# Residual trunk of SwiGLU feed-forwards, convolution, attention and gated mixing

A Trainium2 kernel in raw Bass, and a series of changes to it. Each change is traced through the code, then its result is given.

The kernel runs a list of phases over one sequence held in SBUF as `x`: gated pairs, residual projections, query/key and value projections, attention and a merge. Weights arrive by DMA into four `raw` slots; the scalar engine makes the high half and the vector engine the low half, and the tensor engine forms each product from three matmuls. The mixer's `A_GATE` phase yields gated tiles in `a_in`, which a causal convolution consumes tap by tap: the vector engine takes `DVE_TILES`, while the scalar and GpSimd engines share `ACT_TILES`. These taps are spread over the gate, query/key and attention steps by lists such as `TAPS_A` and `TAPS_QK`. SBUF areas and PSUM banks are reused by hand, so counted semaphores such as `unit_done`, `pair_out`, `conv_done`, `fan_ready` and `qk_scaled` order their reuse across engines.

## The inputs

The reference program's inputs, by name, type and shape:

~~~text
x: float32 [1, 512, 1024]
ffn1_norm: float32 [2, 1024]
ffn1_w_gate: float32 [2, 1024, 2816]
ffn1_w_up: float32 [2, 1024, 2816]
ffn1_w_down: float32 [2, 2816, 1024]
mix_norm: float32 [2, 1024]
ffn2_norm: float32 [2, 1024]
ffn2_w_gate: float32 [2, 1024, 2816]
ffn2_w_up: float32 [2, 1024, 2816]
ffn2_w_down: float32 [2, 2816, 1024]
ev_w_in: float32 [1, 1024, 2568]
ev_b_f: float32 [1, 8]
ev_conv_w: float32 [1, 31, 512]
ev_conv_b: float32 [1, 512]
ev_conv_norm: float32 [1, 512]
ev_q_norm: float32 [1, 64]
ev_k_norm: float32 [1, 64]
ev_w_out: float32 [1, 1024, 1024]
od_w_in: float32 [1, 1024, 3072]
od_conv_w: float32 [1, 3, 1024]
od_w_out: float32 [1, 1024, 1024]
~~~

## The kernel

This version passes the check below. Parts that the changes do not touch are left out, as marked.

~~~python
import math
from contextlib import ExitStack
import concourse.bass as bass
from concourse import mybir
P = 128
BANKS = 8
EPS = 1e-6
MASKED = -1.0e30
class Phase:
    def __init__(self, kind, units, row_tiles, **more):
        self.kind, self.units, self.row_tiles = kind, units, row_tiles
        self.groups = units // 4
        self.norm = more.get("norm")
        self.next_norm = more.get("next_norm")
        self.gate = more.get("gate")
        self.source = more.get("source")
        self.weights = more.get("weights")
        self.factor = more.get("factor", 1.0)
        self.next = None
def plan(phases):
    unit = pair = gate_act = h = 0
    for n, ph in enumerate(phases):
# ... lines 23 to 33 left out
def trunk(nc, t_in, out):
    f32, f32r = mybir.dt.float32, mybir.dt.float32r
    ACT, ALU, AX = mybir.ActivationFunctionType, mybir.AluOpType, mybir.AxisListType
    x_in = t_in["x"]
    _, S, D = x_in.shape
    FF = t_in["ffn1_w_gate"].shape[2]
    CONV = t_in["ev_conv_w"].shape[2]
    TAPS = t_in["ev_conv_w"].shape[1]
    TAPS_C = t_in["od_conv_w"].shape[1]
    HEADS = t_in["ev_b_f"].shape[1]
    HD = t_in["ev_q_norm"].shape[1]
    ATT = HEADS * HD
    KD, KF, TB = D // P, FF // P, S // P
    CB, AB = CONV // P, ATT // P
    HALF = KF // 2
    QK = 2 * AB
    w = {k: v[0] if v.shape[0] == 1 else v for k, v in t_in.items() if k.startswith(("ev_w", "od_w"))}
    def swiglu(name, layer, norm, next_norm):
        return [
            Phase("pair", 2 * KF, KD, norm=norm, gate="silu",
                  weights=(t_in[name + "_w_gate"][layer], 0, t_in[name + "_w_up"][layer], 0)),
            Phase("resid", 2 * KD, HALF, next_norm=next_norm, source="h", factor=0.5,
                  weights=t_in[name + "_w_down"][layer]),
        ]
# ... lines 58 to 71 left out
    A_GATE, VP, A_OUT = phases[2], phases[4], phases[5]
    LAST = phases[-1]
    base = -(-nc.sbuf_base // 64) * 64
    end = [base]
    def room(nbytes):
        at = end[0]
        end[0] += -(-nbytes // 32) * 32
        return at
    def at(name, shape, dt, offset):
        return nc.alloc_sbuf_tensor_at(name, shape, dt, offset=offset)
    def own(name, shape, dt=f32):
        return at(name, shape, dt, room(4 * math.prod(shape[1:])))
    ROW = 4 * S
    SLOT = P * HALF
    x = own("x", [P, KD, S])
    XG = room(2 * KD * ROW)
    xg_hi, xg_lo = at("xg_hi", [P, KD, S], f32r, XG), at("xg_lo", [P, KD, S], f32r, XG + KD * ROW)
    H = room(2 * KF * ROW)
# ... lines 90 to 93 left out
    GATE, ACTED, SCALED, HID = room(2 * ROW), room(2 * ROW), room(ROW), room(ROW)
# ... lines 95 to 101 left out
    WIDE = 2 * P
    ident, ones = own("ident", [P, P]), own("ones", [P, P])
    ident_r, mask_r = own("ident_r", [P, P], f32r), own("mask_r", [P, P + WIDE], f32r)
    GAINS = 6 * KD
    GAIN_COL = [(n % 3 * 2 + n // 3) * KD for n in range(6)]
    FIRST = 2 * KD
    V_CB, V_CN, V_OD = GAINS, GAINS + CB, GAINS + 2 * CB
    V_Q = V_OD + TAPS_C * KD
    NVEC = V_Q + 2
# ... lines 111 to 127 left out
    VAT = H + 4 * AB * ROW
    v_hi, v_lo = at("v_hi", [P, TB, ATT], f32r, VAT), at("v_lo", [P, TB, ATT], f32r, VAT + TB * ATT * 4)
    wf_hi, wf_lo = at("wf_hi", [P, KD, P], f32r, VAT), at("wf_lo", [P, KD, P], f32r, VAT + KD * P * 4)
    CAT = VAT + 2 * TB * ATT * 4
# ... lines 132 to 134 left out
    AIN = CAT + 2 * KD * ROW
# ... lines 136 to 142 left out
    NORM_AT = H + (AB + 2) * ROW
# ... lines 144 to 151 left out
    NPROD = 4
# ... lines 153 to 157 left out
    HALF_ROWS = [TB, TB // 2]
    PT = [XG + 2 * sum(HALF_ROWS) * WIDE * 4 * par for par in range(2)]
# ... lines 160 to 163 left out
    NPR = 8
    PROBS_B = PT[1] + 2 * sum(HALF_ROWS) * WIDE * 4
# ... lines 166 to 174 left out
    DVE_TILES, ACT_TILES = [0, 2], [1, 3]
    TAPS_A, TAPS_QK = [0, 4, 3, 4, 4, 4, 4, 4], [2, 2, 4, 2, 4, 1, 4, 4]
    assert sum(TAPS_A) + sum(TAPS_QK[:2]) == TAPS
    TAPS_T = 1
    ACT_TAPS_A, ACT_TAPS_QK, ACT_TAPS_V, ACT_TAPS_T = [3, 3, 4, 3], [2, 3, 4, 4, 4, 4, 4, 4], [4, 4, 4], 2
    assert sum(ACT_TAPS_A) + sum(ACT_TAPS_QK) + sum(ACT_TAPS_V) + 4 * ACT_TAPS_T == TAPS * len(ACT_TILES)
    HEAD_ORDER = [half * AB + j for j in range(AB) for half in range(2)]
    CUM_AT = 6
    V_FANS = [(1, 2), (2, 1), (3, 1)]
    Q_ORDER = [TB - 1, TB - 2, 1, 0]
    TILES = HEADS * TB
    PAIRS = TILES // 2
    CHUNKS = PAIRS // 2
    INV_AT, TURN_AT, PT_AT, PV_AT, OUT_AT = 1, 2, 3, 5, 8
    STEPS = TB * (AB - 1) + OUT_AT + 2
    NEXT_SPLIT = (12, 14)
    def every(t, offset, period, count):
        n = (t - offset) // period
        return n if t >= offset and (t - offset) % period == 0 and n < count else None
    def tile_of(i):
        return 2 * (i // (2 * TB)) + i % 2, Q_ORDER[i // 2 % TB]
    def probs(i, n):
        return (probs_a, probs_b)[i // 4 % 2][:, i % 4, 0:n]
    A_SQ, A_SUM = [4, 6, 8, 14], PAIRS
    assert sorted(Q_ORDER) == list(range(TB))
    MERGE_AT = (STEPS - 4, STEPS - 3)
    SILU_AT = [(0, 2), (0, 3), (1, 0), (1, 1)]
    SRC = {"h": (h_hi, h_lo), "y": (y_hi, y_lo)}
    def raws(ap):
        return ap.bitcast(f32)
    with ExitStack() as ctx:
        bank = [ctx.enter_context(nc.psum_tensor(f"bank{i}", [P, S], f32)) for i in range(BANKS)]
        def sem(name):
            return ctx.enter_context(nc.semaphore(name))
# ... lines 209 to 224 left out
            sem("gate_scaled"), sem("gate_acted"), sem("gate_ready"), sem("pair_out"))
        hhi_ready, hlo_ready = sem("hhi_ready"), sem("hlo_ready")
        step = sem("step")
        wf_cleared, wfhi_ready, wflo_ready, f_done = (
            sem("wf_cleared"), sem("wfhi_ready"), sem("wflo_ready"), sem("f_done"))
        col_done, col_ready = sem("col_done"), sem("col_ready")
        lf_abs, lf_exp, lf_log, cum_ready = (
            sem("lf_abs"), sem("lf_exp"), sem("lf_log"), sem("cum_ready"))
        cum_cleared, cumhi_ready, cumlo_ready = sem("cum_cleared"), sem("cumhi_ready"), sem("cumlo_ready")
        a_rstd, v_done = sem("a_rstd"), sem("v_done")
        inv_ready, probs_ready = sem("inv_ready"), sem("probs_ready")
        pt_cleared = sem("pt_cleared")
        fan_ready, rsel_ready, rsel_step = sem("fan_ready"), sem("rsel_ready"), sem("rsel_step")
        qk_out, qk_sq, qk_sum = sem("qk_out"), sem("qk_sq"), sem("qk_sum")
        qk_mean, qk_root, qk_rstd, qk_fanned = sem("qk_mean"), sem("qk_root"), sem("qk_rstd"), sem("qk_fanned")
        qk_scaled, qkhi_ready, qklo_ready = sem("qk_scaled"), sem("qkhi_ready"), sem("qklo_ready")
        vhi_ready, vlo_ready = sem("vhi_ready"), sem("vlo_ready")
        scores_done, max_ready, exp_done = sem("scores_done"), sem("max_ready"), sem("exp_done")
        probs_turned, pthi_ready, ptlo_ready, pv_done = (
# ... lines 244 to 254 left out
        def out_unit(g, u):
            return g % 2 * 4 + u, CB if g < 2 else 0
        def unit_view(ph, tensor, slot):
            if ph.kind == "v":
                return tensor[:, slot, 0:2 * ATT].rearrange("p (k n) -> p k n", k=2)
            return tensor[:, slot, 0:ph.row_tiles * P].rearrange("p (k n) -> p k n", k=ph.row_tiles)
        @block.sync
        def _(sp):
            def load(ph, g, u):
# ... lines 264 to 285 left out
                else:
                    sp.wait_ge(wlo_ready, g * 4 + (ph.unit0 + u - 3))
                sp.dma_start(unit_view(ph, raw, u), src).then_inc(w_arrived[u], 16)
            def load_vectors():
                for n, name in enumerate(("mix_norm", "ffn2_norm")):
# ... lines 291 to 308 left out
            QD = D // len(x_arrived)
# ... lines 310 to 330 left out
        def _(pool):
# ... lines 332 to 335 left out
            pool.affine_select(out=ident[:, :], in_=ident[:, :], compare_op=ALU.not_equal, fill=1.0, base=0,
                               pattern=[[-1, P]], channel_multiplier=1).then_inc(consts_ready, 1)
            pool.memset(head_sel[:, :, :], 0.0).then_inc(sel_ready, 1)
            pool.wait_ge(sel_ready, 1)
# ... lines 340 to 346 left out
            pool.affine_select(out=mask_r[:, P:2 * P], in_=raws(mask_r[:, P:2 * P]), compare_op=ALU.is_ge,
                               fill=MASKED, base=0, pattern=[[-1, P]], channel_multiplier=1).then_inc(sel_ready, 1)
            def add_squares(norm):
                if norm:
                    pool.wait_ge(ssq_done, norm)
                    pool.memset(sq_sum[:, :], 0.0).then_inc(sq_cleared, 1)
                pool.wait_ge(sq_cleared, norm + 1)
                with pool.Fori(0, KD // 2) as g:
                    for half in range(2):
                        pool.wait_ge(sq_ready, g * 2 + (KD * norm + half + 1))
                        pool.tensor_tensor(sq_sum[:, :], sq_sum[:, :], sq[:, half, :], ALU.add)\
                            .then_inc(sq_added, 1)
                        pool.wait_ge(sq_added, g * 2 + (KD * norm + half + 1))
            pool_taps = [0]
            def add_taps(n):
                for m in range(pool_taps[0], min(pool_taps[0] + n, TAPS * len(ACT_TILES))):
                    b, shift = ACT_TILES[m // TAPS], m % TAPS
                    if shift == 0:
                        continue
                    p = m - m // TAPS - 1
                    pool.wait_ge(tap_made, m + 1)
                    if p:
                        pool.wait_ge(tap_added, p)
                    pool.tensor_tensor(conv[:, b, shift:S], conv[:, b, shift:S], tap_prod[:, p % NPROD, 0:S - shift],
                                       ALU.add).then_inc(tap_added, 1)
                pool_taps[0] += n
            def build_fan(n):
                pool.memset(head_fan[n][:, :, :], 0.0).then_inc(fan_ready, 1)
                pool.wait_ge(fan_ready, 3 * n + 1)
                for half in range(2):
                    view = head_fan[n][:, half::2, :].rearrange("r j (a c) -> r j a c", a=2)
                    pool.affine_select(out=view, in_=view, compare_op=ALU.not_equal, fill=1.0,
                                       base=-2 * (half * AB + n * AB // 2),
                                       pattern=[[-2, AB // 2], [-1, 2], [0, HD]], channel_multiplier=1)\
                        .then_inc(fan_ready, 1)
                pool.wait_ge(fan_ready, 3 * n + 3)
            def gates(ph):
                pool.wait_ge(rstd_ready, ph.norm + 1)
                n = ph.units // 2
                def one(f, par):
                    src = gate if ph.gate == "none" else acted
                    if ph.gate == "none":
                        pool.wait_ge(gate_scaled, f + (ph.pair0 + 1))
                    else:
                        pool.wait_ge(gate_acted, f + (ph.act0 + 1))
                    if not isinstance(f, int) or ph.pair0 + f > 0:
                        pool.wait_ge(pair_out, f + ph.pair0)
                    pool.tensor_tensor(scaled[:, :], src[:, par, :], rstd[:, :], ALU.mult).then_inc(gate_ready, 1)
                one(0, 0)
                one(1, 1)
                if ph is A_GATE:
                    for f in range(2, n):
                        one(f, f % 2)
                        add_taps(ACT_TAPS_A[2 * f - 4])
                        add_taps(ACT_TAPS_A[2 * f - 3])
                else:
                    with pool.Fori(1, n // 2) as g:
                        for par in range(2):
                            one(g * 2 + par, par)
            for ph in phases:
# ... lines 407 to 412 left out
                if ph.kind == "pair":
                    gates(ph)
                if ph.kind == "single":
                    with pool.Fori(0, KD) as f:
                        pool.wait_ge(conv3_done, f + 1)
                        tile = c_out[:, bass.ds(f, 1), :]
                        pool.tensor_tensor(tile, tile, rstd[:, :].unsqueeze(1), ALU.mult).then_inc(y_gated, 1)
                if ph is A_GATE:
                    pool.wait_ge(pair_out, ph.pair0 + CB)
                    build_fan(0)
                    pool.wait_ge(rstd_ready, 2)
                    pool.wait_ge(gate_acted, ph.act0 + CB)
                    pool.memset(raws(row_sel[:, :, :]), 0.0).then_inc(rsel_step, 1)
                    for n, off in enumerate(range(0, P, 32)):
                        pool.wait_ge(rsel_step, n + 1)
                        done = rsel_ready if off == P - 32 else rsel_step
                        pool.affine_select(out=row_sel[:, :, :], in_=raws(row_sel[:, :, :]), compare_op=ALU.not_equal,
                                           fill=1.0, base=-off, pattern=[[-1, HEADS], [0, P]],
                                           channel_multiplier=1).then_inc(done, 1)
                    for n in range(QK):
                        add_taps(ACT_TAPS_QK[n])
                        if n == 3:
                            pool.wait_ge(conv_done, 1)
                            build_fan(1)
                        if n == CUM_AT - 1:
                            pool.memset(raws(cum_r[:, :]), 0.0).then_inc(cum_cleared, 1)
                            pool.memset(raws(ncum_r[:, :]), 0.0).then_inc(cum_cleared, 1)
                if ph is VP:
                    add_taps(sum(ACT_TAPS_V))
                    pool.wait_ge(unit_done, ph.unit0 + ph.units)
                    for par in range(2):
                        for pt in (pt_hi[par], pt_lo[par]):
                            for c in range(2):
                                pool.memset(raws(pt[c][:, HALF_ROWS[c] - 1, 0:P]), 0.0).then_inc(pt_cleared, 1)
                    pool.wait_ge(ssq_done, 2)
                    for t in range(STEPS):
# ... lines 449 to 456 left out
                        if t in A_SQ[1:]:
# ... lines 458 to 462 left out
                            pool.tensor_tensor(sq_sum[:, :], first, sq[:, b % 2, :], ALU.add).then_inc(a_added, 1)
                    pool.wait_ge(a_rstd, 1)
                    for b in range(CB):
                        pool.tensor_tensor(conv[:, b, :], conv[:, b, :], rstd[:, :], ALU.mult).then_inc(a_scaled, 1)
# ... lines 467 to 471 left out
        def _(act):
            act.dma_start(first_rows[:, :], t_in["ffn1_norm"].rearrange("l (k p) -> (l k) p", p=P))\
                .then_inc(first_arrived, 16)
            def split_hi(ph, g, u):
# ... lines 476 to 485 left out
                else:
                    act.wait_ge(w_arrived[u % 4], g * 16 + 16 * (i // 4 + 1))
                    act.wait_ge(unit_done, g * 4 + (i - 1))
                act.activation(w_hi[:, u % 2, 0:n], raw[:, u % 4, 0:n], ACT.Copy).then_inc(whi_ready, 1)
            def new_x(j, half, norm):
                act.wait_ge(x_new, j + (KD * norm + 1))
                if not isinstance(j, int) or KD * norm + j >= 2:
                    act.wait_ge(sq_added, j + (KD * norm - 1))
                one = bass.ds(j, 1)
                act.activation(xg_hi[:, one, :], x[:, one, :], ACT.Copy, scale=vec[:, bass.ds(j + GAIN_COL[norm], 1)])\
                    .then_inc(xhi_ready, 1)
                act.activation(sq[:, half:half + 1, :], x[:, one, :], ACT.Square).then_inc(sq_ready, 1)
            def norm_root(ready, n, mean, out_root, done):
                act.wait_ge(ready, n)
                act.activation(out_root, mean, ACT.Sqrt).then_inc(done, 1)
            def pair(ph):
                def group(g):
                    first = isinstance(g, int) and g == 0
                    for u in range(4):
# ... lines 505 to 509 left out
                        if ph is A_GATE and first and u == 3:
                            act.wait_ge(wf_arrived, 32)
                            act.wait_ge(wf_cleared, 2)
                            act.activation(wf_hi[:, :, 0:HEADS], wf_raw[:, :, :], ACT.Copy).then_inc(wfhi_ready, 1)
                        if first and u == 0:
                            norm_root(mean_ready, ph.norm + 1, mean_sq[:, :], root[:, :], root_ready)
                            split_hi(ph, g, 3)
                        if u % 2 == 0 and ph.gate != "none":
                            func = ACT.Silu if ph.gate == "silu" else ACT.Sigmoid
                            act.wait_ge(gate_scaled, f + (ph.pair0 + 1))
                            if not first:
                                act.wait_ge(gate_ready, f + (ph.pair0 - 1))
                            act.activation(acted[:, par, :], gate[:, par, :], func).then_inc(gate_acted, 1)
                        if ph is A_GATE and not first:
                            conv_taps(ACT_TAPS_A[u])
                        if u % 2 == 1 and ph.gate == "silu":
                            act.wait_ge(pair_out, f + (ph.pair0 + 1))
                            act.activation(h_hi[:, bass.ds(f, 1), :], hid[:, :], ACT.Copy).then_inc(hhi_ready, 1)
                run_groups(ph, group)
# ... lines 529 to 576 left out
            def conv_taps(n):
                for m in range(act_taps[0], min(act_taps[0] + n, TAPS * len(ACT_TILES))):
                    b, shift = ACT_TILES[m // TAPS], m % TAPS
                    k = TAPS - 1 - shift
                    wk = conv_w[:, k * CB + b:k * CB + b + 1]
                    if shift == 0:
                        act.wait_ge(pair_out, A_GATE.pair0 + b + 1)
                        act.activation(conv[:, b, :], a_in[:, b, :], ACT.Identity, scale=wk,
                                       bias=vec[:, V_CB + b:V_CB + b + 1]).then_inc(tap_made, 1)
                        continue
                    p = m - m // TAPS - 1
                    if p >= NPROD:
                        act.wait_ge(tap_added, p - NPROD + 1)
                    act.activation(tap_prod[:, p % NPROD, 0:S - shift], a_in[:, b, 0:S - shift], ACT.Copy,
                                   scale=wk).then_inc(tap_made, 1)
                act_taps[0] += n
            def qk_high(n):
                t = HEAD_ORDER[n]
                dst = q_hi if t < AB else k_hi
                act.wait_ge(qk_scaled, n + 1)
                act.activation(dst[:, t % AB, :], qk_nrm[:, n % 2, :], ACT.Copy,
                               scale=qk_gain[:, t // AB:t // AB + 1]).then_inc(qkhi_ready, 1)
            def norm_squares(b, n):
                if n >= 2:
                    act.wait_ge(a_added, n - 1)
                act.activation(sq[:, n % 2, :], conv[:, b, :], ACT.Square).then_inc(a_sq, 1)
            def conv_silu(b):
                act.wait_ge(a_scaled, b + 1)
                act.activation(a_act[b][:, :], conv[:, b, :], ACT.Silu,
                               scale=vec[:, V_CN + b:V_CN + b + 1]).then_inc(a_acted, 1)
                act.wait_ge(a_acted, b + 1)
                act.activation(cat_hi[:, b, :], a_act[b][:, :], ACT.Copy).then_inc(ahi_ready, 1)
            def attention(ph):
                for t in range(STEPS):
# ... lines 611 to 619 left out
                    if 0 <= t - PT_AT < PAIRS:
                        for i in (2 * (t - PT_AT), 2 * (t - PT_AT) + 1):
# ... lines 622 to 626 left out
                            act.activation(pt_hi[par][chunk % 2][:, 0:qb + 1, c0:c0 + P],
                                           bank[4 + par][:, 0:(qb + 1) * P].rearrange("p (k q) -> p k q", q=P),
                                           ACT.Copy).then_inc(pthi_ready, 1)
                    if t < PAIRS:
                        for i in (2 * t, 2 * t + 1):
# ... lines 632 to 641 left out
                    if t in A_SQ:
                        n = A_SQ.index(t)
                        if n < 2:
                            act.wait_ge(conv_done, 1)
                            act.wait_ge(tap_added, (TAPS - 1) * n)
                        elif n == 2:
                            act.wait_ge(tap_added, (TAPS - 1) * 2)
                        else:
                            act.wait_ge(conv_done, 2)
                        norm_squares((0, 1, 3, 2)[n], n)
                    if t == A_SUM + 1:
                        norm_root(am_ready, 1, a_mean[:, :], a_root[:, :], ar_ready)
            act.wait_ge(consts_ready, 3)
            act.activation(ident_r[:, :], ident[:, :], ACT.Copy).then_inc(identr_ready, 1)
            act.wait_ge(first_ready, 1)
            new_x(0, 0, 0)
# ... lines 658 to 663 left out
            for ph in phases:
# ... lines 665 to 670 left out
                elif ph.kind == "single":
                    for i in range(ph.units):
                        split_hi(ph, i // 4, i % 4 + 2)
                        act.wait_ge(y_out, i + 1)
                        act.activation(y_hi[:, i, :], hid[:, :], ACT.Copy).then_inc(yhi_ready, 1)
                elif ph.kind == "qk":
                    act.wait_ge(vec_ready, 2)
                    act.activation(qk_gain[:, 0:1], vec[:, V_Q:V_Q + 1], ACT.Copy, scale=1.0 / math.sqrt(HD))\
                        .then_inc(qgain_ready, 1)
                    act.activation(qk_gain[:, 1:2], vec[:, V_Q + 1:V_Q + 2], ACT.Copy).then_inc(qgain_ready, 1)
                    for i in range(ph.units):
                        if i == AB + 1:
                            norm_root(qk_mean, 1, h_mean[:, :], h_root[:, :], qk_root)
                        split_hi(ph, i // 4, i % 4 + 2)
                        act.wait_ge(qk_out, i + 1)
                        if i >= 4:
                            act.wait_ge(qk_sum, i - 3)
                        act.activation(qk_sq_at[i % 4], qk_raw[:, i, :], ACT.Square).then_inc(qk_sq, 1)
                        if i == 1:
                            act.wait_ge(lf_abs, 1)
                            act.activation(lf[2][:, :], lf[1][:, :], ACT.Exp, scale=-1.0).then_inc(lf_exp, 1)
                            act.wait_ge(lf_exp, 1)
                            act.activation(lf[3][:, :], lf[2][:, :], ACT.Ln, bias=1.0).then_inc(lf_log, 1)
                        if i == CUM_AT:
                            act.wait_ge(cum_ready, 1)
                            act.wait_ge(cum_cleared, 2)
                            for r in range(0, P, HD):
                                act.activation(cum_r[r:r + HEADS, :], cum[:, :], ACT.Copy).then_inc(cumhi_ready, 1)
                                act.activation(ncum_r[r:r + HEADS, :], cum[:, :], ACT.Copy, scale=-1.0)\
                                    .then_inc(cumhi_ready, 1)
                        conv_taps(ACT_TAPS_QK[i])
                elif ph.kind == "v":
# ... lines 703 to 715 left out
                    for tb in range(TB):
                        if tb < TB - 1:
                            act.wait_ge(v_done, tb + 1)
                        else:
                            act.wait_ge(unit_done, ph.unit0 + ph.units)
# ... lines 721 to 724 left out
        def _(dve):
            links = [0]
            def link(instruction):
                links[0] += 1
                instruction.then_inc(step, 1)
                dve.wait_ge(step, links[0])
            def run_groups(ph, group):
                group(0)
                if ph.groups > 2:
                    with dve.Fori(1, ph.groups - 1) as g:
                        group(g)
                if ph.groups > 1:
                    group(ph.groups - 1)
            def split_lo(ph, g, u):
                if u >= 4 and isinstance(g, int) and g == ph.groups - 1:
                    ph, g, u = ph.next, 0, u - 4
                    if ph is None:
                        return
                n = ph.row_tiles * P
                dve.wait_ge(whi_ready, g * 4 + (ph.unit0 + u + 1))
                dve.tensor_tensor(w_lo[:, u % 2, 0:n], raw[:, u % 4, 0:n], raws(w_hi[:, u % 2, 0:n]), ALU.subtract)\
                    .then_inc(wlo_ready, 1)
            def xg_low(j, norm):
                dve.wait_ge(xhi_ready, j + (KD * norm + 1))
                one = bass.ds(j, 1)
                dve.scalar_tensor_tensor(xg_lo[:, one, :], x[:, one, :], vec[:, bass.ds(j + GAIN_COL[norm], 1)],
                                         raws(xg_hi[:, one, :]), ALU.mult, ALU.subtract).then_inc(xlo_ready, 1)
            def invert(mean, rough_, corr_, out_):
                link(dve.tensor_tensor(corr_, rough_, rough_, ALU.mult))
                link(dve.scalar_tensor_tensor(corr_, corr_, -0.5, mean, ALU.mult, ALU.mult))
                return dve.scalar_tensor_tensor(out_, corr_, 1.5, rough_, ALU.add, ALU.mult)
            tap_order = [(b, n) for b in DVE_TILES for n in range(TAPS)]
            taps, tap_step = [0], {}
            def conv_taps(n):
                for b, shift in tap_order[taps[0]:taps[0] + n]:
                    k = TAPS - 1 - shift
                    wk = conv_w[:, k * CB + b:k * CB + b + 1]
                    src = a_in[:, b, :]
                    if shift == 0:
                        dve.wait_ge(pair_out, A_GATE.pair0 + b + 1)
                        op = dve.tensor_scalar(conv[:, b, :], src, wk, vec[:, V_CB + b:V_CB + b + 1],
                                               ALU.mult, ALU.add)
                    else:
                        dve.wait_ge(step, tap_step[b])
                        op = dve.scalar_tensor_tensor(conv[:, b, shift:S], src[:, 0:S - shift], wk,
                                                      conv[:, b, shift:S], ALU.mult, ALU.add)
                    if k == 0:
                        op.then_inc(conv_done, 1)
                    else:
                        links[0] += 1
                        op.then_inc(step, 1)
                        tap_step[b] = links[0]
                taps[0] += n
            def pair(ph):
                def group(g):
                    first = isinstance(g, int) and g == 0
                    for u in range(4):
# ... lines 782 to 789 left out
                            split_lo(ph, g, 4)
                        if first and u == 3 and ph is phases[0]:
                            dve.wait_ge(vec_turned, 2)
                            dve.tensor_copy(vec[:, FIRST:NVEC], bank[7][:, 0:NVEC - FIRST]).then_inc(vec_ready, 1)
                            dve.tensor_copy(conv_w[:, :], bank[7][:, P:P + TAPS * CB]).then_inc(vec_ready, 1)
                        if first and u == 0:
                            dve.wait_ge(ssq_done, ph.norm + 1)
                            dve.tensor_scalar(mean_sq[:, :], bank[6][:, :], 1.0 / D, EPS, ALU.mult, ALU.add)\
                                .then_inc(mean_ready, 1)
                            dve.wait_ge(root_ready, ph.norm + 1)
                            link(dve.reciprocal(rough[:, :], root[:, :]))
                            split_lo(ph, g, 3)
                            invert(mean_sq[:, :], rough[:, :], corr[:, :], rstd[:, :]).then_inc(rstd_ready, 1)
                            dve.wait_ge(rstd_ready, ph.norm + 1)
                        dve.wait_ge(unit_done, g * 4 + (ph.unit0 + u + 1))
                        if u % 2 == 0:
                            dve.tensor_tensor(gate[:, half, :], bank[u][:, :], rstd[:, :], ALU.mult)\
                                .then_inc(gate_scaled, 1)
                            if ph is A_GATE:
                                conv_taps(TAPS_A[4 * g + u])
                            continue
                        dve.wait_ge(gate_ready, f + (ph.pair0 + 1))
                        if ph.gate == "silu":
                            dve.tensor_tensor(hid[:, :], bank[u][:, :], scaled[:, :], ALU.mult).then_inc(pair_out, 1)
                            dve.wait_ge(hhi_ready, f + (ph.h0 + 1))
                            one = bass.ds(f, 1)
                            dve.tensor_tensor(h_lo[:, one, :], hid[:, :].unsqueeze(1), raws(h_hi[:, one, :]),
                                              ALU.subtract).then_inc(hlo_ready, 1)
                        elif ph.gate == "sigmoid":
                            dve.tensor_tensor(a_in[:, f, :], bank[u][:, :], scaled[:, :], ALU.mult).then_inc(pair_out, 1)
                            conv_taps(TAPS_A[4 * g + u])
                        else:
                            c1, o1 = c_in[:, bass.ds(f, 1), :], c_out[:, bass.ds(f, 1), :]
                            dve.tensor_tensor(c1, bank[u][:, :].unsqueeze(1), scaled[:, :].unsqueeze(1), ALU.mult)\
                                .then_inc(pair_out, 1)
                            dve.wait_ge(pair_out, f + (ph.pair0 + 1))
                            for s in range(TAPS_C):
                                wk = vec[:, bass.ds(f + (V_OD + (TAPS_C - 1 - s) * KD), 1)]
                                if s == 0:
# ... lines 829 to 875 left out
            def qk_low(n):
                t = HEAD_ORDER[n]
                lo, hi = (q_lo, q_hi) if t < AB else (k_lo, k_hi)
                dve.wait_ge(qk_fanned, n + 1)
                fanned = bank[(4 if n < AB else 6) + n % 2]
                dve.tensor_tensor(qk_nrm[:, n % 2, :], qk_raw[:, n, :], fanned[:, :], ALU.mult)\
                    .then_inc(qk_scaled, 1)
                dve.wait_ge(qkhi_ready, n + 1)
                dve.scalar_tensor_tensor(lo[:, t % AB, :], qk_nrm[:, n % 2, :], qk_gain[:, t // AB:t // AB + 1],
                                         raws(hi[:, t % AB, :]), ALU.mult, ALU.subtract).then_inc(qklo_ready, 1)
            heads = slice(0, 2 * HEADS)
            def head_mean(n):
                dve.wait_ge(qk_sum, AB * n)
                dve.tensor_scalar(h_mean[:, :], bank[6][heads, :], 1.0 / HD, EPS, ALU.mult, ALU.add)\
                    .then_inc(qk_mean, 1)
            def head_rough(n):
                dve.wait_ge(qk_root, n)
                link(dve.reciprocal(h_rough[:, :], h_root[:, :]))
            def head_invert(n):
                invert(h_mean[:, :], h_rough[:, :], h_corr[:, :], head_rstd[n - 1][:, :]).then_inc(qk_rstd, 1)
            def conv_norm(t):
                if t == A_SUM + 1:
                    dve.wait_ge(a_sum, 1)
                    dve.tensor_scalar(a_mean[:, :], bank[3][:, :], 1.0 / CONV, EPS, ALU.mult, ALU.add)\
                        .then_inc(am_ready, 1)
                if t in (A_SUM + 2, A_SUM + 3):
                    dve.wait_ge(ar_ready, 1)
                    for half in range(2):
                        n = (t - A_SUM - 2) * 2 + half
                        part = slice(n * P, (n + 1) * P)
                        link(dve.reciprocal(a_rough[:, part], a_root[:, part]))
                if t == A_SUM + 4:
                    link(dve.tensor_tensor(a_corr[:, :], a_rough[:, :], a_rough[:, :], ALU.mult))
                    link(dve.scalar_tensor_tensor(a_corr[:, :], a_corr[:, :], -0.5, a_mean[:, :], ALU.mult, ALU.mult))
                    dve.scalar_tensor_tensor(rstd[:, :], a_corr[:, :], 1.5, a_rough[:, :], ALU.add, ALU.mult)\
                        .then_inc(a_rstd, 1)
            def attention(ph):
                head_mean(2)
# ... lines 914 to 919 left out
                qk_low(3)
                dve.wait_ge(cumhi_ready, 2 * (P // HD))
                for r in range(32, P, HD):
                    dve.tensor_tensor(cum_r[r:r + HEADS, :], cum[:, :], raws(cum_r[0:HEADS, :]), ALU.subtract)\
# ... lines 924 to 932 left out
                for t in range(STEPS):
                    if 0 <= t - INV_AT < PAIRS:
                        cols = slice(2 * (t - INV_AT), 2 * (t - INV_AT) + 2)
                        dve.wait_ge(exp_done, 2 * (t - INV_AT) + 2)
                        dve.reciprocal(row_inv[:, cols], row_sum[:, cols]).then_inc(inv_ready, 1)
                    if t < PAIRS:
                        for i in (2 * t, 2 * t + 1):
# ... lines 940 to 943 left out
                    for par in range(2):
                        j = every(t, OUT_AT + par, TB, AB)
                        if j is not None:
                            p0 = par * HD
                            dve.wait_ge(ohi_ready, 2 * j + par + 1)
                            dve.tensor_tensor(cat_lo[p0:p0 + HD, CB + j, :], bank[6 + par][p0:p0 + HD, :],
                                              raws(cat_hi[p0:p0 + HD, CB + j, :]), ALU.subtract).then_inc(olo_ready, 1)
                    if 0 <= t - PT_AT < PAIRS:
                        for i in (2 * (t - PT_AT), 2 * (t - PT_AT) + 1):
                            qb, par, c = tile_of(i)[1], i % 2, i // 4 % 2
                            dve.wait_ge(pthi_ready, i + 1)
                            dst = (slice(None), slice(0, qb + 1), slice(qb % 2 * P, (qb % 2 + 1) * P))
                            dve.tensor_tensor(pt_lo[par][c][dst],
                                              bank[4 + par][:, 0:(qb + 1) * P].rearrange("p (k q) -> p k q", q=P),
                                              raws(pt_hi[par][c][dst]), ALU.subtract).then_inc(ptlo_ready, 1)
                    if QK - 3 + t < QK:
                        qk_low(QK - 3 + t)
                    conv_taps(TAPS_T)
                    conv_norm(t)
                    if t in NEXT_SPLIT:
                        split_lo(ph, 0, 4 + NEXT_SPLIT.index(t))
            dve.wait_ge(first_turned, 1)
            dve.tensor_copy(vec[:, 0:FIRST], bank[7][:, 0:FIRST]).then_inc(first_ready, 1)
            for j in range(KD + 1):
                if j < KD:
                    dve.wait_ge(x_turned, j + 1)
                    dve.tensor_copy(x[:, j, :], bank[4 + j % 2][:, :]).then_inc(x_new, 1)
# ... lines 971 to 1025 left out
        def _(pe):
            def product(dst, a, b, start, stop):
                pe.matmul(dst, a[0], b[0], start=start, stop=False)
                pe.matmul(dst, a[0], b[1], start=False, stop=False)
                return pe.matmul(dst, a[1], b[0], start=False, stop=stop)
            def weights(ph, u):
                return [unit_view(ph, t, u % 2) for t in (w_hi, w_lo)]
            def run_groups(ph, group):
                peeled = 2 if ph is LAST else 1
                for g in range(min(peeled, ph.groups)):
                    group(g)
                if ph.groups > peeled:
                    with pe.Fori(peeled, ph.groups) as g:
                        group(g)
            def projection(ph, g, u, wait_x=False, before=None):
                if before is None:
                    pe.wait_ge(wlo_ready, g * 4 + (ph.unit0 + u + 1))
# ... lines 1043 to 1087 left out
            def turn_in(k):
                for j in ((0, 1, 2) if k == 0 else (k + 2,)):
                    if j < KD:
                        turn_x(j)
                if k == 0:
                    pe.wait_ge(wlo_ready, 1)
# ... lines 1094 to 1122 left out
            X_LAST = KD * 6
            def turn_out(j, half):
                pe.wait_ge(x_new, j + (X_LAST + 1))
                if not isinstance(j, int) or j >= 2:
                    pe.wait_ge(out_staged, j - 1)
                for tb in range(TB):
                    last = pe.transpose(bank[6 + half][:, tb * P:(tb + 1) * P], fin[:, half, tb * P:(tb + 1) * P],
                                        ident[:, :])
                last.then_inc(out_turned, 1)
            def merge_part(ph, g, u, ks):
                wh, wl = weights(ph, u)
                tile, k0 = out_unit(g, u)
                for k in ks:
                    if g == 0 and u == 0:
                        pe.wait_ge(olo_ready, 2 * k + 2)
                    elif g == 2 and u == 0:
                        pe.wait_ge(alo_ready, k + 1)
                    last = product(bank[tile][:, :], (wh[:, k, :], wl[:, k, :]),
                                   (cat_hi[:, k0 + k, :], cat_lo[:, k0 + k, :]), g < 2 and k == 0, g >= 2 and k == CB - 1)
                if ks[-1] == CB - 1:
                    last.then_inc(unit_done, 1)
            def merge(ph):
                for g in range(ph.groups):
                    for u in range(4):
                        pe.wait_ge(wlo_ready, 4 * g + ph.unit0 + u + 1)
                        merge_part(ph, g, u, [CB - 1] if g == 0 and u < 2 else list(range(CB)))
            def attention():
                def scores(t):
# ... lines 1151 to 1172 left out
                    for h, rows, dst in both:
                        pe.matmul(dst[:, c0:c0 + WIDE], ident_r[:, :], mask_r[:, P - m0:P - m0 + WIDE],
                                  start=False, stop=True).then_inc(scores_done, 1)
                def turn(t):
                    if t == 0:
# ... lines 1178 to 1202 left out
                for t in range(STEPS):
                    if t < PAIRS:
                        scores(t)
                    if t == A_SUM:
                        pe.wait_ge(exp_done, 2 * t)
                        pe.wait_ge(a_added, CB - 1)
                        pe.matmul(bank[3][:, :], ones[:, :], sq_sum[:, :], start=True, stop=True).then_inc(a_sum, 1)
                    if QK - 3 + t < QK:
                        fan(QK - 3 + t)
# ... lines 1212 to 1214 left out
                            weigh(chunk, par)
                    if 0 <= t - TURN_AT < PAIRS:
                        turn(t - TURN_AT)
                    if t in MERGE_AT:
                        n = MERGE_AT.index(t)
                        pe.wait_ge(wlo_ready, A_OUT.unit0 + n + 1)
                        merge_part(A_OUT, 0, n, list(range(CB - 1)))
            def fan(n):
                if n == 0:
                    pe.wait_ge(fan_ready, 3)
                    pe.wait_ge(col_ready, 1)
                if n == AB:
                    pe.wait_ge(fan_ready, 6)
                if n % AB == 0:
                    pe.wait_ge(qk_rstd, n // AB + 1)
                if n >= 2:
                    pe.wait_ge(qk_scaled, n - 1)
                pe.matmul(bank[(4 if n < AB else 6) + n % 2][:, :], head_fan[n // AB][:, n % AB, :], head_rstd[n // AB][:, :],
                          start=True, stop=True).then_inc(qk_fanned, 1)
            def head_sum(n):
                pe.wait_ge(qk_sq, n + 1)
                if n == AB:
                    pe.wait_ge(qk_mean, 1)
                pe.matmul(bank[6][0:2 * HEADS, :], head_sel[:, HEAD_ORDER[n], :], qk_sq_at[n % 4],
                          start=n % AB == 0, stop=n % AB == AB - 1).then_inc(qk_sum, 1)
# ... lines 1240 to 1242 left out
            for ph in phases:
# ... lines 1244 to 1249 left out
                elif ph.kind == "single":
                    for i in range(ph.units):
                        if i >= 4:
                            pe.wait_ge(y_out, i - 3)
                        else:
                            pe.wait_ge((gate_scaled, pair_out)[i % 2], ph.pair_end - 1 + i // 2)
                        projection(ph, i // 4, i % 4)
                elif ph.kind == "qk":
# ... lines 1258 to 1263 left out
                    for i in range(ph.units):
                        if i >= 4:
                            pe.wait_ge(qk_out, i - 3)
                        else:
                            pe.wait_ge((gate_scaled, pair_out)[i % 2], A_GATE.pair0 + CB - 1 + i // 2)
                        projection(ph, i // 4, i % 4)
                        if i >= 2:
# ... lines 1271 to 1274 left out
                elif ph.kind == "v":
                    for u in range(ph.units):
                        pe.wait_ge(wlo_ready, ph.unit0 + u + 1)
                        wh, wl = weights(ph, u)
                        for tb in range(TB):
# ... lines 1280 to 1288 left out
                            elif u == ph.units - 1:
                                last.then_inc(v_done, 1)
                            if (u, tb) in ((0, 0), (0, 1)):
                                head_sum(QK - 2 + tb)
                            elif (u, tb) in V_FANS:
                                fan(2 + V_FANS.index((u, tb)))
                    pe.wait_ge(cumlo_ready, 2 * (P // HD))
                    pe.wait_ge(rsel_ready, 1)
                    attention()
_INS = ["x", "ffn1_norm", "ffn1_w_gate", "ffn1_w_up", "ffn1_w_down", "mix_norm", "ffn2_norm", "ffn2_w_gate",
        "ffn2_w_up", "ffn2_w_down", "ev_w_in", "ev_b_f", "ev_conv_w", "ev_conv_b", "ev_conv_norm", "ev_q_norm",
        "ev_k_norm", "ev_w_out", "od_w_in", "od_conv_w", "od_w_out"]
def kernel(**inputs):
# ... lines 1302 to 1306 left out
    for name in _INS:
        a = np.ascontiguousarray(inputs[name])
        arrays[f"in_{name}"] = a
        t_in[name] = nc.dram_tensor(f"in_{name}", a.shape, mybir.dt.from_np(a.dtype), kind="ExternalInput").ap()
    out = nc.dram_tensor("out", inputs["x"].shape, mybir.dt.float32, kind="ExternalOutput").ap()
# ... lines 1312 to 1314 left out
~~~

## The check

Each version is built for the chip and then run in the instruction-level simulator with its race detector on. The run must end, and the outputs must be finite and agree with the reference within bounds. A version can fail by a data race (a PSUM bank conflict among them), a semaphore race, a deadlock, NaN or inf, wrong values, a read of memory that it has not written, or a refusal by the build. The simulator fills memory that was never written with NaN and refuses most reads of bytes that still belong to an earlier tile.

## Change 1, to the kernel above

~~~diff
--- before.py
+++ after.py
@@ -816,7 +816,8 @@
                             dve.tensor_tensor(h_lo[:, one, :], hid[:, :].unsqueeze(1), raws(h_hi[:, one, :]),
                                               ALU.subtract).then_inc(hlo_ready, 1)
                         elif ph.gate == "sigmoid":
-                            dve.tensor_tensor(a_in[:, f, :], bank[u][:, :], scaled[:, :], ALU.mult).then_inc(pair_out, 1)
+                            dst = bank[7][:, :] if f == DVE_TILES[0] else a_in[:, f, :]
+                            dve.tensor_tensor(dst, bank[u][:, :], scaled[:, :], ALU.mult).then_inc(pair_out, 1)
                             conv_taps(TAPS_A[4 * g + u])
                         else:
                             c1, o1 = c_in[:, bass.ds(f, 1), :], c_out[:, bass.ds(f, 1), :]
~~~

The change makes the vector engine write the sigmoid product of tile `DVE_TILES[0]` to `bank[7]`, where it wrote every such tile to `a_in`. Two things are to be checked: whether `bank[7]` is free of other accesses when that product is written, and whether the `a_in[:, b, :]` that the vector `conv_taps` reads for that tile holds the product.

The f = 0 product is issued in group 0, unit 1 of `A_GATE`, behind the `unit_done` wait for that unit. The Trainium skill, in "TensorE: Matmul & The Clock Gate", states that matmuls complete in program order, so the count covers older tensor-engine writes. The vector copies from `bank[7]` into `vec` and `conv_w` belong to `phases[0]` or come before it, earlier on the same queue, and the gate units are read from `bank[u]` with u from 0 to 3. The write itself meets none of these.

The next line is `conv_taps(TAPS_A[4 * g + u])`, four taps, beginning with b = 0, shift 0. Its `pair_out` wait is met by the product that has just gone to `bank[7]`, yet `src` is `a_in[:, 0, :]`. `AIN` is counted through `CAT` and `VAT` from `H`, the area taken for the feed-forward's hidden halves. The bytes of tile 0 therefore still belong to the hidden halves, and the tap reads them as `a_in`. The simulator refuses that read; a chip would convolve old hidden values.

Verdict: it reads memory that it has not written, or goes out of bounds.

Result: the version read memory that it had not written, or went out of bounds.

~~~text
RuntimeError: Attempt to read data for sbuf tensor a_in_99 (id: 56) accessed memory that's potentially conflicting with
  - h_lo_53 (line 81, 
~~~

## Change 2, to the kernel above

This one passes the check and is taken as given; a later change starts from it.

~~~diff
--- before.py
+++ after.py
@@ -231,7 +231,7 @@
         lf_abs, lf_exp, lf_log, cum_ready = (
             sem("lf_abs"), sem("lf_exp"), sem("lf_log"), sem("cum_ready"))
         cum_cleared, cumhi_ready, cumlo_ready = sem("cum_cleared"), sem("cumhi_ready"), sem("cumlo_ready")
-        a_rstd, v_done = sem("a_rstd"), sem("v_done")
+        a_rstd, conv_moved, v_done = sem("a_rstd"), sem("conv_moved"), sem("v_done")
         inv_ready, probs_ready = sem("inv_ready"), sem("probs_ready")
         pt_cleared = sem("pt_cleared")
         fan_ready, rsel_ready, rsel_step = sem("fan_ready"), sem("rsel_ready"), sem("rsel_step")
@@ -419,7 +419,17 @@
                         pool.tensor_tensor(tile, tile, rstd[:, :].unsqueeze(1), ALU.mult).then_inc(y_gated, 1)
                 if ph is A_GATE:
                     pool.wait_ge(pair_out, ph.pair0 + CB)
-                    build_fan(0)
+                    for n in range(2):
+                        pool.memset(head_fan[n][:, :, :], 0.0).then_inc(fan_ready, 1)
+                    pool.wait_ge(fan_ready, 2)
+                    for n in range(2):
+                        for half in range(2):
+                            view = head_fan[n][:, half::2, :].rearrange("r j (a c) -> r j a c", a=2)
+                            pool.affine_select(out=view, in_=view, compare_op=ALU.not_equal, fill=1.0,
+                                               base=-2 * (half * AB + n * AB // 2),
+                                               pattern=[[-2, AB // 2], [-1, 2], [0, HD]], channel_multiplier=1)\
+                                .then_inc(fan_ready, 1)
+                    pool.wait_ge(fan_ready, 6)
                     pool.wait_ge(rstd_ready, 2)
                     pool.wait_ge(gate_acted, ph.act0 + CB)
                     pool.memset(raws(row_sel[:, :, :]), 0.0).then_inc(rsel_step, 1)
@@ -431,9 +441,6 @@
                                            channel_multiplier=1).then_inc(done, 1)
                     for n in range(QK):
                         add_taps(ACT_TAPS_QK[n])
-                        if n == 3:
-                            pool.wait_ge(conv_done, 1)
-                            build_fan(1)
                         if n == CUM_AT - 1:
                             pool.memset(raws(cum_r[:, :]), 0.0).then_inc(cum_cleared, 1)
                             pool.memset(raws(ncum_r[:, :]), 0.0).then_inc(cum_cleared, 1)
@@ -687,6 +694,9 @@
                             act.wait_ge(qk_sum, i - 3)
                         act.activation(qk_sq_at[i % 4], qk_raw[:, i, :], ACT.Square).then_inc(qk_sq, 1)
                         if i == 1:
+                            act.wait_ge(conv_done, 1)
+                            act.activation(bank[7][:, :], a_in[:, DVE_TILES[1], :], ACT.Copy).then_inc(conv_moved, 1)
+                        if i == 1:
                             act.wait_ge(lf_abs, 1)
                             act.activation(lf[2][:, :], lf[1][:, :], ACT.Exp, scale=-1.0).then_inc(lf_exp, 1)
                             act.wait_ge(lf_exp, 1)
@@ -755,13 +765,16 @@
                 return dve.scalar_tensor_tensor(out_, corr_, 1.5, rough_, ALU.add, ALU.mult)
             tap_order = [(b, n) for b in DVE_TILES for n in range(TAPS)]
             taps, tap_step = [0], {}
-            def conv_taps(n):
+            def conv_taps(n, late=False):
                 for b, shift in tap_order[taps[0]:taps[0] + n]:
                     k = TAPS - 1 - shift
                     wk = conv_w[:, k * CB + b:k * CB + b + 1]
-                    src = a_in[:, b, :]
+                    src = a_in[:, b, :] if late else bank[7][:, :]
                     if shift == 0:
-                        dve.wait_ge(pair_out, A_GATE.pair0 + b + 1)
+                        if b == DVE_TILES[0]:
+                            dve.wait_ge(pair_out, A_GATE.pair0 + b + 1)
+                        else:
+                            dve.wait_ge(conv_moved, 1)
                         op = dve.tensor_scalar(conv[:, b, :], src, wk, vec[:, V_CB + b:V_CB + b + 1],
                                                ALU.mult, ALU.add)
                     else:
@@ -816,7 +829,8 @@
                             dve.tensor_tensor(h_lo[:, one, :], hid[:, :].unsqueeze(1), raws(h_hi[:, one, :]),
                                               ALU.subtract).then_inc(hlo_ready, 1)
                         elif ph.gate == "sigmoid":
-                            dve.tensor_tensor(a_in[:, f, :], bank[u][:, :], scaled[:, :], ALU.mult).then_inc(pair_out, 1)
+                            dst = bank[7][:, :] if f == DVE_TILES[0] else a_in[:, f, :]
+                            dve.tensor_tensor(dst, bank[u][:, :], scaled[:, :], ALU.mult).then_inc(pair_out, 1)
                             conv_taps(TAPS_A[4 * g + u])
                         else:
                             c1, o1 = c_in[:, bass.ds(f, 1), :], c_out[:, bass.ds(f, 1), :]
@@ -958,7 +972,7 @@
                                               raws(pt_hi[par][c][dst]), ALU.subtract).then_inc(ptlo_ready, 1)
                     if QK - 3 + t < QK:
                         qk_low(QK - 3 + t)
-                    conv_taps(TAPS_T)
+                    conv_taps(TAPS_T, late=True)
                     conv_norm(t)
                     if t in NEXT_SPLIT:
                         split_lo(ph, 0, 4 + NEXT_SPLIT.index(t))
@@ -1221,10 +1235,8 @@
                         merge_part(A_OUT, 0, n, list(range(CB - 1)))
             def fan(n):
                 if n == 0:
-                    pe.wait_ge(fan_ready, 3)
+                    pe.wait_ge(fan_ready, 6)
                     pe.wait_ge(col_ready, 1)
-                if n == AB:
-                    pe.wait_ge(fan_ready, 6)
                 if n % AB == 0:
                     pe.wait_ge(qk_rstd, n // AB + 1)
                 if n >= 2:
~~~

## Change 3, to the kernel above

~~~diff
--- before.py
+++ after.py
@@ -370,16 +370,6 @@
                     pool.tensor_tensor(conv[:, b, shift:S], conv[:, b, shift:S], tap_prod[:, p % NPROD, 0:S - shift],
                                        ALU.add).then_inc(tap_added, 1)
                 pool_taps[0] += n
-            def build_fan(n):
-                pool.memset(head_fan[n][:, :, :], 0.0).then_inc(fan_ready, 1)
-                pool.wait_ge(fan_ready, 3 * n + 1)
-                for half in range(2):
-                    view = head_fan[n][:, half::2, :].rearrange("r j (a c) -> r j a c", a=2)
-                    pool.affine_select(out=view, in_=view, compare_op=ALU.not_equal, fill=1.0,
-                                       base=-2 * (half * AB + n * AB // 2),
-                                       pattern=[[-2, AB // 2], [-1, 2], [0, HD]], channel_multiplier=1)\
-                        .then_inc(fan_ready, 1)
-                pool.wait_ge(fan_ready, 3 * n + 3)
             def gates(ph):
                 pool.wait_ge(rstd_ready, ph.norm + 1)
                 n = ph.units // 2
@@ -419,7 +409,17 @@
                         pool.tensor_tensor(tile, tile, rstd[:, :].unsqueeze(1), ALU.mult).then_inc(y_gated, 1)
                 if ph is A_GATE:
                     pool.wait_ge(pair_out, ph.pair0 + CB)
-                    build_fan(0)
+                    for n in range(2):
+                        pool.memset(head_fan[n][:, :, :], 0.0).then_inc(fan_ready, 1)
+                    pool.wait_ge(fan_ready, 2)
+                    for n in range(2):
+                        for half in range(2):
+                            view = head_fan[n][:, half::2, :].rearrange("r j (a c) -> r j a c", a=2)
+                            pool.affine_select(out=view, in_=view, compare_op=ALU.not_equal, fill=1.0,
+                                               base=-2 * (half * AB + n * AB // 2),
+                                               pattern=[[-2, AB // 2], [-1, 2], [0, HD]], channel_multiplier=1)\
+                                .then_inc(fan_ready, 1)
+                    pool.wait_ge(fan_ready, 6)
                     pool.wait_ge(rstd_ready, 2)
                     pool.wait_ge(gate_acted, ph.act0 + CB)
                     pool.memset(raws(row_sel[:, :, :]), 0.0).then_inc(rsel_step, 1)
@@ -431,9 +431,6 @@
                                            channel_multiplier=1).then_inc(done, 1)
                     for n in range(QK):
                         add_taps(ACT_TAPS_QK[n])
-                        if n == 3:
-                            pool.wait_ge(conv_done, 1)
-                            build_fan(1)
                         if n == CUM_AT - 1:
                             pool.memset(raws(cum_r[:, :]), 0.0).then_inc(cum_cleared, 1)
                             pool.memset(raws(ncum_r[:, :]), 0.0).then_inc(cum_cleared, 1)
@@ -1221,10 +1218,8 @@
                         merge_part(A_OUT, 0, n, list(range(CB - 1)))
             def fan(n):
                 if n == 0:
-                    pe.wait_ge(fan_ready, 3)
+                    pe.wait_ge(fan_ready, 6)
                     pe.wait_ge(col_ready, 1)
-                if n == AB:
-                    pe.wait_ge(fan_ready, 6)
                 if n % AB == 0:
                     pe.wait_ge(qk_rstd, n // AB + 1)
                 if n >= 2:
~~~

The change builds both `head_fan` tensors together after the last gated pair, drops `build_fan` and its `conv_done` wait, and has `fan(0)` wait for `fan_ready` at 6. Two things are to be checked: whether the bytes of `head_fan[1]` hold nothing that the vector `conv_taps` still reads from `a_in` at its memset, and whether `fan_ready` at 6 means that both tensors are complete.

The wait in front of the two memsets is `pool.wait_ge(pair_out, ph.pair0 + CB)`. Its last increment is the vector engine's f = 3 product, in group 1, unit 3. Entries 0 to 6 of `TAPS_A` sum to 23, so shifts 0 to 22 of tile 0 are issued before that product. `conv_taps(TAPS_A[7])`, shifts 23 to 26, is issued after it, and `TAPS_QK[:2]` brings shifts 27 to 30. All eight read `a_in[:, 0, 0:S - shift]`.

The deleted `pool.wait_ge(conv_done, 1)` held the `head_fan[1]` memset until the tap with k == 0, shift 30, was done, because `head_fan[1]` reuses the bytes of that tile. Now the memset is ordered behind the product only. The first tap after the product, shift 23, reads `a_in` while GpSimd may already be writing zeros over it, and no semaphore separates the two.

The count itself is right: two memsets and four selects make 6, so `fan(0)` does wait for both tensors. It orders only the later reader, not the earlier `a_in` reads.

Verdict: it fails with a data race.

Result: the version failed with a data race.

~~~text
RaceCondition: Single-core race (core 0)
WRITE(head_fan1_115) without proper synchronization with prior op READ(a_in_99) which is DVE instruction #214, but this WRITE is only synchronized with DVE instructions through #213.
Prior Instruction I-3430 : DVE TensorScalarPtr wait:S[step]>=29 out=[dt.float32@conv_97_set+23:[[2048, 128], [1, 489]]] in=[dt.float32@a_in_99_set:[[2048, 128], [1, 489]], dt.float32@conv_w_70_set+28:[[124, 128], [1, 1]], dt.float32@conv_97_set+23:[[2048, 128], [1, 489]]] op0=AluOpType.mult reverse0=False op1=AluOpType.add reverse1=False apply_transpose=False is_tensor_scalar_addr=False is_scalar_tensor_tensor=True is_tensor_tensor_scan=False negate_second_output=False  update:S[step]++1
[cut]
~~~

## Change 4, on top of change 2

This one passes the check and is taken as given; later changes start from it.

~~~diff
--- before.py
+++ after.py
@@ -370,16 +370,6 @@
                     pool.tensor_tensor(conv[:, b, shift:S], conv[:, b, shift:S], tap_prod[:, p % NPROD, 0:S - shift],
                                        ALU.add).then_inc(tap_added, 1)
                 pool_taps[0] += n
-            def build_fan(n):
-                pool.memset(head_fan[n][:, :, :], 0.0).then_inc(fan_ready, 1)
-                pool.wait_ge(fan_ready, 3 * n + 1)
-                for half in range(2):
-                    view = head_fan[n][:, half::2, :].rearrange("r j (a c) -> r j a c", a=2)
-                    pool.affine_select(out=view, in_=view, compare_op=ALU.not_equal, fill=1.0,
-                                       base=-2 * (half * AB + n * AB // 2),
-                                       pattern=[[-2, AB // 2], [-1, 2], [0, HD]], channel_multiplier=1)\
-                        .then_inc(fan_ready, 1)
-                pool.wait_ge(fan_ready, 3 * n + 3)
             def gates(ph):
                 pool.wait_ge(rstd_ready, ph.norm + 1)
                 n = ph.units // 2
~~~

## Change 5, on top of change 4

~~~diff
--- before.py
+++ after.py
@@ -962,7 +962,7 @@
                                               raws(pt_hi[par][c][dst]), ALU.subtract).then_inc(ptlo_ready, 1)
                     if QK - 3 + t < QK:
                         qk_low(QK - 3 + t)
-                    conv_taps(TAPS_T, late=True)
+                    conv_taps(TAPS_T)
                     conv_norm(t)
                     if t in NEXT_SPLIT:
                         split_lo(ph, 0, 4 + NEXT_SPLIT.index(t))
@@ -1225,8 +1225,10 @@
                         merge_part(A_OUT, 0, n, list(range(CB - 1)))
             def fan(n):
                 if n == 0:
+                    pe.wait_ge(fan_ready, 3)
+                    pe.wait_ge(col_ready, 1)
+                if n == AB:
                     pe.wait_ge(fan_ready, 6)
-                    pe.wait_ge(col_ready, 1)
                 if n % AB == 0:
                     pe.wait_ge(qk_rstd, n // AB + 1)
                 if n >= 2:
~~~

The change makes the attention taps read `bank[7]` in place of `a_in`, and splits the tensor engine's fan wait into `fan_ready` at 3 for `fan(0)` and 6 for `fan(AB)`. Two things are to be checked: whether `fan_ready` at 3 means that `head_fan[0]` is complete, and whether `bank[7]` still holds tile `DVE_TILES[1]`, with no other engine using it, through the attention taps.

`fan_ready` counts two memsets first, then the selects of `head_fan[0]` as 3 and 4. At 3 half of `head_fan[0]` is unselected, so the count alone is too low. But `fan(0)` also waits for `qk_rstd`, which depends on `qk_root` from the scalar engine's unit 5. That engine's unit 1 tap m = 17 waits for `tap_added` at 13, an add GpSimd issues after `pool.wait_ge(fan_ready, 6)`. The tensor is complete when read.

Before attention come 27 + 23 = 50 vector taps, so the tap at t = 0 is shift 19 of tile 2, behind `qk_low(5)`. That call waits for `fan(5)`, whose `start=True` matmul overwrites all of `bank[7]`, so tile 2 is gone. `fan(7)` writes `bank[7]` again and waits for `qk_scaled` at 6, which `qk_low(5)` raises before the tap. It waits for `qk_scaled`, not for the tap, so a tensor-engine write and a vector read can meet in one bank. "PSUM — Partial Sum Buffer" in the Trainium skill gives that as a hardware error, not arbitrated.

Verdict: it fails with a data race.

Result: the version failed with a data race.

~~~text
PsumBankConflict: PSUM bank conflict (core 0): DVE READ(bank7) and the earlier PE WRITE(bank7) both use PSUM bank 7, partitions 0-31, and nothing orders them: the earlier instruction is PE instruction #2181 and engine DVE is only synchronized with PE instructions through #2155. Two engines may not access one 2048-byte PSUM bank within the same 32-partition quadrant at the same time, reads included and whether or not their bytes overlap (here partitions 0-127 on PE and 0-127 on DVE): the bank is one single-ported RAM per partition and the hardware does not arbitrate. On trn2 the NEFF runs to completion and NRT reports TRAINIUM_NC_ERROR_TYPE_PSUM_COLLISION (NRT_EXEC_COMPLETED_WITH_ERR, code 1004), a colliding read can return corrupted data and a colliding Activation or DVE write is mostly dropped; measured for every pairing of a PE write, an Activation read or write and a DVE read or write in one block, clean across quadrants and across banks. Order the two with a semaphore wait, or put them on different banks. (neuron-cc's scheduler fences such pairs, in a pass concourse does not run; Tile serializes the accesses to each PSUM bank.)
[cut]
~~~

## Change 6, on top of change 4

~~~diff
--- before.py
+++ after.py
@@ -819,8 +819,7 @@
                             dve.tensor_tensor(h_lo[:, one, :], hid[:, :].unsqueeze(1), raws(h_hi[:, one, :]),
                                               ALU.subtract).then_inc(hlo_ready, 1)
                         elif ph.gate == "sigmoid":
-                            dst = bank[7][:, :] if f == DVE_TILES[0] else a_in[:, f, :]
-                            dve.tensor_tensor(dst, bank[u][:, :], scaled[:, :], ALU.mult).then_inc(pair_out, 1)
+                            dve.tensor_tensor(a_in[:, f, :], bank[u][:, :], scaled[:, :], ALU.mult).then_inc(pair_out, 1)
                             conv_taps(TAPS_A[4 * g + u])
                         else:
                             c1, o1 = c_in[:, bass.ds(f, 1), :], c_out[:, bass.ds(f, 1), :]
~~~

The change writes every sigmoid product to `a_in` again, tile `DVE_TILES[0]` included, and leaves the early vector taps reading `bank[7]`. Two things are to be checked: whether `bank[7]` holds the product of tile `DVE_TILES[0]` when the vector `conv_taps` starts on it, and whether the `pair_out` wait at shift 0 orders those taps behind the write of the bytes they read.

In `A_GATE`, group 0, unit 1, the vector engine now writes the f = 0 product to `a_in[:, 0, :]`. The next line, `conv_taps(TAPS_A[4 * g + u])`, issues four taps, beginning with b = 0, shift 0. These are early calls with `late=False`, so `src` is `bank[7][:, :]`, and the shift 0 `tensor_scalar` reads all 512 columns. The printed vector copies show what the bank received in `phases[0]`: turned parameters, in columns 0 to `NVEC - FIRST` and in the 124 columns from `P`. The product is not among them, and the full-width read runs past those columns into PSUM that was never written.

The wait at shift 0 is `dve.wait_ge(pair_out, A_GATE.pair0 + b + 1)`. The f = 0 product raises it, so it is met, but that product's bytes are in `a_in`. It orders the tap behind a write of other memory. The scalar copy into `bank[7]` supplies tile 2 and waits for `conv_done`, which tile 0's last tap raises, so it comes after all 31 taps of tile 0. A chip would convolve stale PSUM contents.

Verdict: it reads memory that it has not written, or goes out of bounds.

Result: the version read memory that it had not written, or went out of bounds.

~~~text
RuntimeError: Attempt to read data for psum tensor bank7 (id: 8) accessed memory that's partially uninitialized
~~~
